# A change to a kernel

A Trainium2 kernel in raw Bass. Each change is traced through the code before it is run; then its result is given, and at the end why.

## The inputs

From the reference program:

~~~python
D_MODEL = 1024
BATCH = 1
SEQ = 512
DEPTH = 1
HEAD_DIM = 64
SB_WIDTH = D_MODEL // 2
N_HEADS_SB = SB_WIDTH // HEAD_DIM
DSA_WIDTH = D_MODEL // 2
N_HEADS_DSA = DSA_WIDTH // HEAD_DIM
KV_DIM = HEAD_DIM
IDX_HEADS = 8
IDX_DIM = 64
INDEX_TOPK_MAX = 256
BLOCK_Q = 128
REL_BUCKETS = 32
REL_MAX_DIST = 128
N_EXPERTS = 16
N_GROUPS = 4
EXPERTS_PER_GROUP = N_EXPERTS // N_GROUPS
TOP_K = 2
D_EXPERT = D_MODEL // 2
N_MOD = 6
EPS = 1e-6
IN_SIZES = [SB_WIDTH, SB_WIDTH, SB_WIDTH,
            DSA_WIDTH, KV_DIM, KV_DIM,
            IDX_HEADS * IDX_DIM, IDX_DIM, IDX_HEADS,
            D_MODEL, D_MODEL]
N_IN = int(sum(IN_SIZES))
IN_OFFSETS = [int(o) for o in np.cumsum(IN_SIZES)[:-1]]
kernel_name = "hybrid_stickbreak_dsa_grouped_moe_adaln"
_drawn_inputs = setup_inputs
def setup_inputs(seed: int = 0) -> dict:
    key = jax.random.key(seed)
    ks = jax.random.split(key, 20)
    f32 = jnp.float32
    nrm = lambda k, shape, s: jax.random.normal(k, shape, f32) * s
    return {
        "x": nrm(ks[0], (BATCH, SEQ, D_MODEL), 1.0),
        "c": nrm(ks[1], (BATCH, D_MODEL), 1.0),
        "w_ada": nrm(ks[2], (DEPTH, D_MODEL, N_MOD * D_MODEL), 0.5 * D_MODEL ** -0.5),
        "b_ada": nrm(ks[3], (DEPTH, N_MOD * D_MODEL), 0.02),
        "norm1_g": 1.0 + nrm(ks[4], (DEPTH, D_MODEL), 0.02),
        "w_in": nrm(ks[5], (DEPTH, D_MODEL, N_IN), D_MODEL ** -0.5),
        "q_norm_g": 1.0 + nrm(ks[6], (DEPTH, HEAD_DIM), 0.02),
        "k_norm_g": 1.0 + nrm(ks[7], (DEPTH, KV_DIM), 0.02),
        "rel_bias": nrm(ks[8], (REL_BUCKETS, N_HEADS_DSA), 0.5),
        "w_o_a": nrm(ks[9], (DEPTH, SB_WIDTH, D_MODEL), SB_WIDTH ** -0.5),
        "w_o_b": nrm(ks[10], (DEPTH, DSA_WIDTH, D_MODEL), DSA_WIDTH ** -0.5),
        "w_out": nrm(ks[11], (DEPTH, D_MODEL, D_MODEL), D_MODEL ** -0.5),
        "norm2_g": 1.0 + nrm(ks[12], (DEPTH, D_MODEL), 0.02),
        "router_w": nrm(ks[13], (D_MODEL, N_EXPERTS), D_MODEL ** -0.5),
        "router_b": nrm(ks[14], (N_EXPERTS,), 0.01),
        "w_gate": nrm(ks[15], (DEPTH, N_EXPERTS, D_MODEL, D_EXPERT), D_MODEL ** -0.5),
        "w_up": nrm(ks[16], (DEPTH, N_EXPERTS, D_MODEL, D_EXPERT), D_MODEL ** -0.5),
        "w_down": nrm(ks[17], (DEPTH, N_EXPERTS, D_EXPERT, D_MODEL), D_EXPERT ** -0.5),
    }
def setup_inputs(seed=0):
    import zlib
    import numpy as np
    out = dict(_drawn_inputs(seed))
    spreads = {}
    factors = {'norm1_g': 5.329,
     'q_norm_g': 8.0,
     'k_norm_g': 8.0,
     'rel_bias': 3.441,
     'norm2_g': 3.106,
     'router_b': 3.045}
    for name, (base, spread) in spreads.items():
        noise = np.random.default_rng([zlib.crc32(name.encode()), seed]).standard_normal(out[name].shape)
        drawn = base * np.exp(spread * noise) if base else spread * noise
        out[name] = __import__('jax').numpy.asarray(drawn.astype(out[name].dtype))
    for name, factor in factors.items():
        out[name] = (out[name] * factor).astype(out[name].dtype)
    return out
~~~

## The kernel

This version passes the check below. Parts that the changes do not touch are left out, as marked.

~~~python
from contextlib import ExitStack
import numpy as np
import concourse.bass as bass
from concourse import mybir
F32 = mybir.dt.float32
F32R = mybir.dt.float32r
BF16 = mybir.dt.bfloat16
I32 = mybir.dt.int32
ALU = mybir.AluOpType
ACT = mybir.ActivationFunctionType
AX = mybir.AxisListType
P = 128
D = 1024
S = 512
KD = D // P
NT = S // P
DH = 64
HEADS = 8
HW = HEADS * DH
TOPK = min(256, S // 4)
# ... lines 21 to 28 left out
SCALE = DH ** -0.5
# ... lines 30 to 34 left out
C_QA, C_KA, C_VA, C_QB = 0, HW, 2 * HW, 3 * HW
C_KVB = 4 * HW
C_QI = C_KVB + 2 * DH
# ... lines 38 to 56 left out
def hybrid_layer(nc, x, c, w_ada, b_ada, norm1_g, w_in, q_norm_g, k_norm_g, rel_bias, w_o_a, w_o_b,
                 w_out, norm2_g, router_w, router_b, w_gate, w_up, w_down, onehot, out):
    mod_d = nc.dram_tensor("mod_scratch", [2, 1, 2 * D], F32, kind="Internal").ap()
# ... lines 60 to 62 left out
    def at(name, shape, dt, kb):
        assert BASE + kb * 1024 + int(np.prod(shape[1:])) * (2 if dt == BF16 else 4) <= 229368
        return nc.alloc_sbuf_tensor_at(name, [P] + shape, dt, offset=BASE + int(kb * 1024))
# ... lines 66 to 74 left out
    qkn = at("qkn", [NT, 10, DH], F32, 112)
# ... lines 76 to 78 left out
    qaT = at("qaT", [4, S], F32, 128)
    kaT = at("kaT", [4, S], F32, 136)
    qiT = at("qiT", [4, S], F32, 144)
    qbT = at("qbT", [4, S], F32, 152)
    oaT = [at("oaT_hi", [4, S], F32R, 128), at("oaT_lo", [4, S], F32R, 136)]
    obT = [at("obT_hi", [4, S], F32R, 152), at("obT_lo", [4, S], F32R, 144)]
    va = at("va", [NT, HW], F32, 160)
    kiT = at("kiT", [S], F32, 168)
    kbT = at("kbT", [S], F32, 170)
# ... lines 88 to 91 left out
    acc = [at(f"acc{i}", [2 * D], F32, 174 + 8 * i) for i in range(2)]
    xT = at("xT", [KD, S], F32, 136)
    hfull = at("hfull", [4, S], F32, 190)
# ... lines 95 to 106 stand in the diff
    gate1 = at("gate1", [D], F32, 168)
# ... lines 108 to 145 left out
    ident = tiny("ident", [P])
    ones = tiny("ones", [P])
    slot_t = at("slot_t", [NT, N_EXP, 4], BF16, small[0])
    negones = tiny("negones", [P])
    negtri = tiny("negtri", [P])
    posm = at("posm", [NT, N_EXP], F32, small[0])
    before = tiny("before", [P])
    sc2c, sh2c, g2c, amp2c = (at(n, [KD], F32, small[0] + i / 32)
                                     for i, n in enumerate(("sc2c", "sh2c", "g2c", "amp2c")))
    identb = tiny("identb", [P], BF16)
    slot_w = at("slot_w", [N_EXP], F32, small[0])
    neg_ge = tiny("neg_ge", [P], BF16)
# ... lines 158 to 169 left out
    epsc = tiny("epsc", [1])
    wi = tiny("wi", [NT, HEADS])
    st = tiny("st", [NT, 10])
# ... lines 173 to 181 left out
    with ExitStack() as ctx:
        psum = ctx.enter_context(nc.psum_tensor("ps", [P, 8, 512], F32))
        ps = [psum[:, i, :] for i in range(8)]
        zt = [psum[:, 0:2, :], psum[:, 2:4, :]]
        sd = psum[:, 5:7, :]
        def sem(name):
            return ctx.enter_context(nc.semaphore(name))
# ... lines 189 to 191 left out
        chunks = []
        def add_w(name, pieces, nk=4):
            chunks.append((name, nk, pieces))
        def add_in(name, col):
            for h in range(2):
                add_w(name, [(0, 512, wk[h][:, :, col:col + 512])])
        ada = w_ada[0].rearrange("(k p) n -> k p n", p=P)
# ... lines 199 to 212 left out
        def add_mod(ks):
            n, a = P * len(ks), P * ks[0]
            step = KD // len(ks)
            for c0 in range(0, KD, step):
                rows = w_ada[0][P * c0:P * c0 + P * step].rearrange("(k p) n -> p k n", p=P)
                add_w("ad0", [(0, n, rows[:, :, D + a:D + a + n]), (n, 2 * n, rows[:, :, a:a + n])], step)
        for ks in PARTS:
            add_mod(ks)
# ... lines 221 to 232 stand in the diff
        N_PROJ = len(chunks)
# ... lines 234 to 246 left out
        first = {}
        for n, ch in enumerate(chunks):
            first.setdefault(ch[0], []).append(n)
        w_of = {}
        for n, ch in enumerate(chunks):
# ... lines 252 to 261 left out
        for n, ch in enumerate(chunks):
# ... lines 263 to 265 left out
        chunk_split = sem("chunk_split")
# ... lines 267 to 270 left out
        ld_toepA, ld_toepB, ld_x2, ld_g1, ld_r2, ld_g2 = (
            sem(n) for n in ("ld_toepA", "ld_toepB", "ld_x2", "ld_gate1", "ld_rows2", "ld_gate2"))
        ld_bada = {part: sem(f"ld_bada{part}") for part in (1, 2)}
        gate_ps, gate_sb, gate_sig = sem("gates_ps"), sem("gates_sb"), sem("gates_sig")
        st_bias, st_mod, st_out = sem("st_bias"), sem("st_mod"), sem("st_out")
# ... lines 276 to 280 left out
        bias_ps, bias_sb = sem("bias_ps"), sem("bias_sb")
        seg_ready = sem("seg_ready")
        evac = [sem("evac_low"), sem("evac_high")]
# ... lines 284 to 287 left out
        qk_var, qk_sd, qk_norm = sem("qk_var"), sem("qk_sd"), sem("qk_norm")
        z_ps, z_soft, sp_ready, sp_sum, s_ps, a_ready = (
# ... lines 290 to 295 stand in the diff
            sem(n) for n in ("l_ps", "l_sb", "p_exp", "p_norm", "pT_ps", "pT_sb"))
# ... lines 297 to 313 left out
        first_w_ps, first_w_ok, fetch_begun = sem("first_weights_ps"), sem("first_weights"), sem("first_fetch_begun")
# ... lines 315 to 322 stand in the diff
        seg_at = {name: n for n, (name, _, _) in enumerate(SEGS)}
        def seg_done(name, m):
            return 4 * seg_at[name] + m + 1
        def half_before(name):
            half = SEGS[seg_at[name]][1]
            return 4 * sum(1 for _, h, _ in SEGS[:seg_at[name]] if h == half)
        def bank(name, m):
            return ps[4 * SEGS[seg_at[name]][1] + m]
        used, n_used = [], 0
        for n, ch in enumerate(chunks):
# ... lines 333 to 339 left out
            else:
                n_used += 1
                used.append((w_used, n_used))
        HP = HEADS // 2
# ... lines 344 to 360 stand in the diff
            sp.dma_start(c_col[:, :], c[0].rearrange("(k p) -> p k", p=P),
                         allow_slow_non_contiguous=True).then_inc(ld_c, 16)
            def load(n):
                if raw_prev[n] is not None:
                    sp.wait_ge(chunk_split, raw_prev[n] + 1)
                name, nk, pieces = chunks[n]
                r = raw_slot[n]
                for a, b, src in pieces:
                    sp.dma_start(cols(raw[r], a, b, nk), src).then_inc(raw_in[r], 16)
# ... lines 370 to 425 left out
        def _(pool):
            n_chain = [0]
            def link(ins):
                n_chain[0] += 1
                ins.then_inc(pool_chain, 1)
                pool.wait_ge(pool_chain, n_chain[0])
# ... lines 432 to 457 left out
            pool.dma_start(qkg[:, 0:DH], q_norm_g.partition_broadcast(P).rearrange("p a d -> p (a d)")).then_inc(ld_small, 16)
            pool.dma_start(qkg[:, DH:2 * DH], k_norm_g.partition_broadcast(P).rearrange("p a d -> p (a d)")).then_inc(ld_small, 16)
# ... lines 460 to 462 left out
            for part in (1, 2):
                link(pool.memset(acc[part % 2][:, :], 0.0))
                pool.dma_start(acc[part % 2][0:1, :], b_ada[:, part * 2 * D:(part + 1) * 2 * D]).then_inc(ld_bada[part], 16)
            pool.wait_ge(bias_sb, 2)
            pool.dma_start(bias_d, bv_sb[0:HEADS, :]).then_inc(st_bias, 16)
# ... lines 468 to 486 stand in the diff
            pool.wait_ge(st_mod, 32)
            pool.dma_start(xres[:, :, :], x[0].rearrange("(t p) d -> p t d", p=P)).then_inc(ld_x2, 16)
            pool.dma_start(gate1[:, :], mod_d[0][:, 0:D].partition_broadcast(P).rearrange("p a d -> p (a d)")).then_inc(ld_g1, 16)
# ... lines 490 to 493 left out
            for dst, src in ((amp2r, mod_d[1][:, 0:D]), (shift2r, mod_d[0][:, D:2 * D])):
                pool.dma_start(dst[:, :], src.partition_broadcast(P).rearrange("p a d -> p (a d)")).then_inc(ld_rw2, 16)
            pool.wait_ge(seg_ready, seg_done("ob1", 3))
# ... lines 497 to 504 left out
            pool.dma_start(gate2[:, :], mod_d[1][:, D:2 * D].partition_broadcast(P).rearrange("p a d -> p (a d)")).then_inc(ld_g2, 16)
# ... lines 506 to 545 left out
        def _(pe):
            def split_ready(n):
                pe.wait_ge(chunk_split, n + 1)
# ... lines 549 to 551 left out
                return pe.matmul(o, a[0], b[0], start=False, stop=stop)
# ... lines 553 to 568 stand in the diff
                            xs = slice(0, S) if stationary else slice(P * m, P * m + P)
                            xx = tuple(part[:, kk, xs] for part in X)
                            if stationary:
# ... lines 572 to 589 stand in the diff
            pe.wait_ge(ld_bg, 32)
            pe.matmul(ps[7][:, 256:256 + 3 * KD], bgrow[0:3 * KD, :], ident[0:3 * KD, 0:3 * KD], start=True, stop=True
# ... lines 592 to 598 left out
            H = (act_hi, act_lo)
            def keep_clock(n, o, cols):
                for _ in range(n):
                    pe.matmul(o, ident[:, :], iota[:, :].unsqueeze(1).broadcast_to([P, cols, P]), start=False, stop=False,
                              skip_group_check=True)
            def mq_part(u):
# ... lines 605 to 617 left out
                b0 = bank("misc", 0)
# ... lines 619 to 643 left out
                for m in range(4):
# ... lines 645 to 650 left out
                    if m == 3 and final:
                        pe.wait_ge(bias_sb, 1)
# ... lines 653 to 657 left out
                    if final:
                        last.then_inc(seg_ready, 1)
# ... lines 660 to 666 left out
                    last = x_turned(tt, k, k)
# ... lines 668 to 708 stand in the diff
                if hp:
                    pe.wait_ge(oa_sp, hp)
                for i in range(NT):
                    for r in range(2):
                        o = DH * r
                        a = P * hp + o
# ... lines 715 to 738 stand in the diff
                while n_fill[0] < min(end, 128):
                    t = n_fill[0]
                    n_fill[0] += 1
                    b, kk = t // 8, t % 8
                    n = first[f"g{b // 2}"][0]
                    s_ = spl_slot[w_of[n]]
                    if kk == 0:
                        if b:
                            pe.wait_ge(gate_sb, b)
                        split_ready(n)
                    a = 256 * kk + P * (b % 2)
                    last = three(ps[7][:, :], (w_hi[s_][:, a:a + P], w_lo[s_][:, a:a + P]),
                                 (act_hi[:, kk, :], act_lo[:, kk, :]), kk == 0, kk == 7)
                    if kk == 7:
                        last.then_inc(gate_ps, 1)
            for m, (hp, i) in enumerate(STEPS):
                if m:
# ... lines 756 to 769 stand in the diff
            def logits(p):
                i, hp = UNITS[p]
# ... lines 772 to 792 left out
            def av_b(i, g):
# ... lines 794 to 797 left out
                for b in range(i + 1):
                    for r in range(2):
                        o = DH * r
                        heads = pT[n % 2][:, b, :].rearrange("p (e r s) -> p e r s", e=2, r=2)[:, :, r, :]
# ... lines 802 to 812 stand in the diff
                    if p == 0:
                        pe.wait_ge(oa_sp, HP)
                    turn(p)
                    if p + 2 < len(UNITS):
# ... lines 817 to 822 left out
            pe.wait_ge(l_sb, len(UNITS))
            seg("oa0", oaT)
            pe.wait_ge(pT_sb, 2 * len(UNITS))
# ... lines 826 to 1043 left out
        def _(act):
            n_chain = [0]
            def link(ins):
                n_chain[0] += 1
                ins.then_inc(act_chain, 1)
                act.wait_ge(act_chain, n_chain[0])
# ... lines 1050 to 1071 left out
            def h_high(u):
                act.wait_ge(mod1_sb, u + 1)
                for k in PARTS[u]:
                    src = xT[:, k, :] if k else ps[0][:, :]
# ... lines 1076 to 1078 left out
                    act.activation(hfull[:, k % 4, :], src, ACT.Identity, bias=mod1[:, 0, k:k + 1],
                                   scale=mod1[:, 1, k:k + 1]).then_inc(h_full, 1)
                    act.wait_ge(h_full, k + 1)
                    act.activation(act_hi[:, k, :], hfull[:, k % 4, :], ACT.Copy).then_inc(hT_hi, 1)
# ... lines 1083 to 1096 left out
            def seg_copy(name, dst, scale=1.0):
                half = SEGS[seg_at[name]][1]
# ... lines 1099 to 1112 stand in the diff
                act.wait_ge(seg_ready, seg_done("misc", 1 + r))
                kv = bank("misc", 1 + r)[:, 0:2 * KVW].rearrange("p (t n) -> p t n", t=2)
                rows = slice(2 * r, 2 * r + 2)
                for c_ in range(2):
                    act.activation(vb[:, rows, DH * c_:DH * c_ + DH], kv[:, :, DH:2 * DH], ACT.Copy)
                    act.activation(qkn[:, rows, 8 + c_, :], kv[:, :, 0:DH], ACT.Copy)
                act.activation(wi[:, rows, :], kv[:, :, 2 * DH:KVW], ACT.Copy).then_inc(evac[1], 1 + r)
            for m in range(4):
                act.wait_ge(seg_ready, seg_done("qb", m))
# ... lines 1122 to 1156 stand in the diff
                act.wait_ge(z_ps, m + 1)
# ... lines 1158 to 1162 left out
                act.activation(t, t, ACT.Ln, bias=1.0).then_inc(z_soft, 1)
            def weights(m):
# ... lines 1165 to 1168 left out
                act.activation(ab[i][:, :, :], zt[m % 2][:, :, 0:S - P * i], ACT.Exp).then_inc(a_ready, 1)
            def oa_high(hp):
                act.wait_ge(oa_ps, hp + 1)
                act.activation(oaT[0][:, hp, :], ps[4][:, :], ACT.Copy).then_inc(oa_hi, 1)
            n_gate = [0]
            def gate_rows(triples):
                while n_gate[0] < min(triples // 8, 16):
                    b = n_gate[0]
                    n_gate[0] += 1
                    act.wait_ge(gate_ps, b + 1)
                    g = g_a if b < KD else g_b
                    act.activation(g[:, b % KD, :], ps[7][:, :], ACT.Copy).then_inc(gate_sb, 1)
                    if b % 2:
                        high(next(todo))
            soft(0)
            soft(1)
# ... lines 1185 to 1201 stand in the diff
                i, hp = UNITS[p]
                w = P * (i + 1)
                act.wait_ge(l_sb, p + 1)
                for r in range(2):
                    c_ = 2 * (p % 2) + r
                    act.activation(lrow[p % 2][:, r, 0:w], lrow[p % 2][:, r, 0:w], ACT.Exp, scale=-1.0,
                                   bias=nmax[:, c_:c_ + 1],
                                   accum_out=rsum[:, c_:c_ + 1]).then_inc(p_exp, 1)
            def pT_copy(p):
# ... lines 1211 to 1214 left out
                for r in range(2):
                    h = 2 * hp + r
                    act.wait_ge(pT_ps, 2 * p + r + 1)
                    act.activation(pT[n % 2][:, 0:i + 1, P * (h % 4):P * (h % 4) + P],
                                   ps[4 + r][:, 0:P * (i + 1)].rearrange("p (b s) -> p b s", b=i + 1), ACT.Copy
                                   ).then_inc(pT_sb, 1)
            def ob_high(n):
                i, g = n // 2, n % 2
# ... lines 1223 to 1228 stand in the diff
            for p in range(len(UNITS)):
                gate_rows(FILL_B[p] - 2)
                if p + 1 < len(UNITS):
# ... lines 1232 to 1361 left out
        def _(dve):
            n_chain = [0]
            def link(ins):
                n_chain[0] += 1
                ins.then_inc(dve_chain, 1)
                dve.wait_ge(dve_chain, n_chain[0])
# ... lines 1368 to 1386 left out
            def raw_chunks(count):
                for _ in range(count):
                    n = next(todo, None)
                    if n is not None:
                        low(n) if n in w_of else ada_step(n)
# ... lines 1392 to 1463 left out
            raw_chunks(1)
            for r in range(2):
# ... lines 1466 to 1476 stand in the diff
                link(dve.tensor_tensor(qkn[:, tt], qkn[:, tt], st[:, tt, :].unsqueeze(2).broadcast_to([P, 10, DH]), ALU.mult))
            dve.wait_ge(ld_small, 64)
            for tt in range(NT):
                dve.tensor_tensor(qkn[:, tt, 0:8], qkn[:, tt, 0:8],
                                  qkg[:, 0:DH].unsqueeze(1).broadcast_to([P, 8, DH]), ALU.mult)
# ... lines 1482 to 1496 stand in the diff
                    return
                dve.wait_ge(s_ps, m + 1)
                t = sp_tile(hp, i)
                dve.tensor_tensor(t[:, :, P:], t[:, :, P:], sp_tile(hp, i + 1)[:, :, :], ALU.add).then_inc(sp_sum, 1)
            def oa_low(hp):
# ... lines 1502 to 1527 stand in the diff
                    a, r = rounds.pop(0)
                    sc = score[(a - 1) % 2][:, 0:P * (a + 1)]
                    if r == 0:
                        dve.wait_ge(score_cut, a)
# ... lines 1532 to 1538 stand in the diff
            n_gate = [0]
            def gate_splits(triples):
                while n_gate[0] < min(triples // 8, 16):
                    b = n_gate[0]
# ... lines 1543 to 1562 stand in the diff
                i, hp = UNITS[p]
# ... lines 1564 to 1567 left out
                if p == 0:
                    dve.wait_ge(ld_toepA, 16)
# ... lines 1570 to 1579 left out
            def normal(p):
# ... lines 1581 to 1586 left out
                dve.tensor_tensor(t, t, rsum[:, c_:c_ + 2].unsqueeze(2).broadcast_to([P, 2, w]), ALU.mult).then_inc(p_norm, 1)
            def ob_low(n):
# ... lines 1589 to 1591 left out
                dve.tensor_tensor(obT[1][at_], ps[6][:, 0:2 * P].rearrange("p (e s) -> p e s", e=2),
# ... lines 1593 to 1598 stand in the diff
                if p + 1 < len(UNITS):
# ... lines 1600 to 1609 stand in the diff
                half, k = int(name[2]), {"a": 0, "b": 1}[name[1]]
                dve.wait_ge(gate_sig, 2 * half + k + 1)
                for m in range(4):
                    j = 4 * half + m
                    dve.wait_ge(seg_ready, seg_done(name, m))
                    t = (g_a, g_b)[k][:, j, :]
                    dve.tensor_tensor(t, bank(name, m)[:, :], t, ALU.mult).then_inc(evac[k], 1)
                    if k:
                        dve.wait_ge(evac[1], half_before(name) + m + 1)
                        dve.tensor_tensor(g_a[:, j, :], g_a[:, j, :], t, ALU.add).then_inc(merged_ok, 1)
# ... lines 1620 to 1899 left out
~~~

## The check

Each version is built for the chip and then run in the instruction-level simulator with its race detector on. The run must end, and the outputs must be finite and agree with the reference within bounds. A version can fail by a data race, a semaphore race, a deadlock, NaN or inf, wrong values, a read of memory that it has not written, or a refusal by the build. The simulator fills memory that was never written with NaN and refuses most reads of bytes that still belong to an earlier tile.

## Change 1, to the kernel above

~~~diff
--- before.py
+++ after.py
@@ -95,12 +95,13 @@
     accm = [at(f"accm{i}", [S], F32, 198 + 2 * i) for i in range(2)]
     junk1 = [at(f"junk1{i}", [D], F32, 144 + 4 * i) for i in range(2)]
     bgrow = at("bgrow", [P], F32, 135)
-    modrow = at("modrow", [2 * D], F32, 190)
+    modrow = [at(f"modrow{i}", [512], F32, 193 + 2 * i) for i in range(2)]
     qk_sq = at("qk_sq", [NT, 10, DH], F32, 152)
     sp_late = [[at(f"sp{i}{b}", [2, S - P * i], F32, 174 + b * 3 + (i == 2)) for b in range(2)] for i in (2, 3)]
     sp_soon = [at(f"sp{i}", [2, S - P * i], F32, 180 + 4 * i) for i in range(2)]
     ab = [at(f"ab{i}", [2, S - P * i], F32, 187 + (0, 4, 7, 9)[i]) for i in range(NT)]
-    rel = at("relu_tmp", [2, S], F32, 197)
+    rel = at("relu_tmp", [2, S], F32, 198)
+    rel_early = [at(f"relu_early{i}", [2, 3 * P], F32, (190, 198)[i]) for i in range(2)]
     lrow = [at(f"lrow{i}", [2, S], F32, 182 + 4 * i) for i in range(2)]
     pT = [at("pT0", [NT, S], F32, 190), at("pT1", [NT, S], F32, 160)]
     etmp = [at(f"etmp{i}", [S], F32, 198 + 2 * i) for i in range(2)]
@@ -221,12 +222,12 @@
             add_mq(ks)
         N_EARLY = len(chunks)
         mod1_last = [n for n, ch in enumerate(chunks) if ch[0] == "ad0" and chunks[n + 1][0] == "mq"]
+        add_in("qi", C_QI)
+        add_in("ka", C_KA)
         add_in("qa", C_QA)
-        add_in("ka", C_KA)
-        add_in("qi", C_QI)
         add_in("va", C_VA)
         mixed, rest = chunks[:N_EARLY], ada_list
-        for ch, n in zip(chunks[N_EARLY:], (0, 0, 4, 4, 3, 5, 0, 0)):
+        for ch, n in zip(chunks[N_EARLY:], (0, 0, 2, 3, 5, 6, 0, 0)):
             mixed += rest[:n] + [ch]
             rest = rest[n:]
         chunks = mixed
@@ -290,6 +291,8 @@
             sem(n) for n in ("z_ps", "z_soft", "sp_ready", "sp_sums", "s_ps", "a_ready"))
         oa_ps, oa_hi, oa_sp = sem("oa_ps"), sem("oa_hi"), sem("oa_sp")
         side_ps, side_sb = sem("side_ps"), sem("side_sb")
+        early_ps, early_sb = sem("early_side_ps"), sem("early_side_sb")
+        ada_ps, ada_sb = sem("ada_ps"), sem("ada_sb")
         score_ok, score_cut = sem("score_ok"), sem("score_cut")
         mask_ready = sem("mask_ready")
         l_ps, l_sb, p_exp, p_norm, pT_ps, pT_sb = (
@@ -315,8 +318,7 @@
         rows_in = [sem("rows_in_even"), sem("rows_in_odd")]
         e_in = [sem(f"expert_in{i}") for i in range(E_RAW)]
         e_top, e_split, e_used = sem("expert_hi"), sem("expert_split"), sem("expert_used")
-        SEGS = [("misc", 1, None), ("qb", 0, False), ("qa", 1, True), ("ada1", 0, None),
-                ("ka", 1, True), ("ada2", 1, None), ("qi", 0, True), ("va", 1, False)]
+        SEGS = [("misc", 1, None), ("qb", 0, False), ("qi", 0, True), ("ka", 1, True), ("qa", 0, True), ("va", 1, False)]
         for half in range(2):
             SEGS += [(f"oa{half}", 0, True), (f"ob{half}", 1, True)]
         SEGS += [("wo0", 0, False), ("wo1", 1, False)]
@@ -344,17 +346,15 @@
         STEPS = [(hp, i) for hp in range(HP) for i in range(NT - 1, -1, -1)]
         def sp_tile(hp, i):
             return sp_late[i - 2][hp % 2] if i >= 2 else sp_soon[i]
-        side_a = [[] for _ in STEPS]
-        side_b = [[] for _ in STEPS]
-        for n in range(3 * HP):
-            side_a[1 + n].append(("idx", 1 + n // HP, n % HP))
-        for n in range(3):
-            side_b[1 + n].append(("tr", n, 0))
-        SIDE = [t for a, b in zip(side_a, side_b) for t in a + b]
-        SIDE_TR = 1 + max(n for n, t in enumerate(SIDE) if t[0] == "tr")
+        N_TURN = 3
+        EARLY_SIDE = [("tr", n, 0) for n in range(N_TURN)] + [("idx", 1 + n // HP, n % HP) for n in range(2 * HP)]
+        SIDE_AT = 2
+        ADA_AT = SIDE_AT + len(EARLY_SIDE)
+        N_SIDE = HP
         UNITS = [(i, hp) for i in range(NT) for hp in range(HP)]
         FILL_A = [0] + [4 * m for m in range(1, len(STEPS))]
-        FILL_B = [4 * (len(STEPS) - 1) + 4 * (p + 1) for p in range(len(UNITS))]
+        FILL_T = 4 * (len(STEPS) - 1) + 6
+        FILL_B = [FILL_T + 4 * (p + 1) for p in range(len(UNITS))]
         block = ctx.enter_context(nc.Block())
         @block.sync
         def _(sp):
@@ -468,19 +468,20 @@
             def toep_load(half, signal):
                 pool.dma_start(toep[half][:, :, :], bass.AP(tensor=bias_d.tensor, offset=1 + 4 * half * BIAS_LEN,
                                                             ap=[[1, P], [BIAS_LEN, 4], [1, S]])).then_inc(signal, 16)
-            pool.wait_ge(evac[0], half_before("ada1") + 4)
-            pool.dma_start(mod_d[0], modrow[0:1, :]).then_inc(st_mod, 16)
-            pool.wait_ge(evac[1], half_before("ada2") + 4)
-            pool.dma_start(mod_d[1], modrow[0:1, :]).then_inc(st_mod, 16)
-            for i in range(1, NT):
+            def cut_future(i):
                 pool.wait_ge(score_ok, HEADS * i)
                 cut = score[(i - 1) % 2][:, P * i:P * i + P]
                 pool.affine_select(out=cut, in_=cut, compare_op=ALU.is_ge, fill=FUTURE, base=0,
                                    pattern=[[-1, P]], channel_multiplier=1).then_inc(score_cut, 1)
-                if i == 2:
-                    pool.wait_ge(st_bias, 16)
-                    pool.wait_ge(side_ps, SIDE_TR)
-                    toep_load(0, ld_toepA)
+            cut_future(1)
+            cut_future(2)
+            for part in range(2):
+                pool.wait_ge(ada_sb, part + 1)
+                pool.dma_start(mod_d[part][0].rearrange("(j n) -> j n", j=4), modrow[part][0:P:32, :]).then_inc(st_mod, 16)
+            pool.wait_ge(st_bias, 16)
+            pool.wait_ge(early_ps, N_TURN)
+            toep_load(0, ld_toepA)
+            cut_future(3)
             pool.wait_ge(s_ps, len(STEPS))
             toep_load(1, ld_toepB)
             pool.wait_ge(l_sb, len(UNITS))
@@ -553,16 +554,16 @@
             def wpart(w, k, n0, n1):
                 s_ = spl_slot[w]
                 return (w_hi[s_][:, 512 * k + n0:512 * k + n1], w_lo[s_][:, 512 * k + n0:512 * k + n1])
-            def seg(name, X, between=None):
+            def seg(name, X, between=None, after=None):
                 stationary = SEGS[seg_at[name]][2]
-                if half_before(name):
-                    pe.wait_ge(evac[SEGS[seg_at[name]][1]], half_before(name))
                 raws = first[name]
                 for ci, n in enumerate(raws):
                     split_ready(n)
                     if ci and between:
                         between()
                     for m in range(4):
+                        if ci == 0 and half_before(name):
+                            pe.wait_ge(evac[SEGS[seg_at[name]][1]], half_before(name) - 3 + m)
                         for k in range(4):
                             kk = 4 * ci + k
                             go, end = ci == 0 and k == 0, ci == len(raws) - 1 and k == 3
@@ -572,18 +573,24 @@
                                 last = three(bank(name, m)[:, :], wpart(w_of[n], k, P * m, P * m + P), xx, go, end)
                             else:
                                 last = three(bank(name, m)[:, :], xx, wpart(w_of[n], k, 0, 512), go, end)
+                            if k == 1 and after:
+                                after(8 * ci + 2 * m)
                         if ci == len(raws) - 1:
                             last.then_inc(seg_ready, 1)
                         elif m == 3:
                             last.then_inc(w_used, 1)
-            def ada_seg(part):
-                name = f"ada{part}"
-                if half_before(name):
-                    pe.wait_ge(evac[SEGS[seg_at[name]][1]], half_before(name))
-                pe.wait_ge(chunk_split, first[name][-1] + 1)
-                for m in range(4):
-                    pe.matmul(bank(name, m)[:, :], ones[:, :], acc[part % 2][:, 512 * m:512 * m + 512],
-                              start=True, stop=True).then_inc(seg_ready, 1)
+                        if after:
+                            after(8 * ci + 2 * m + 1)
+            def ada_sums(part):
+                pe.wait_ge(chunk_split, first[f"ada{part}"][-1] + 1)
+                if part == 1:
+                    pe.wait_ge(early_sb, len(EARLY_SIDE) - 1)
+                else:
+                    pe.wait_ge(early_sb, len(EARLY_SIDE))
+                for j in range(4):
+                    last = pe.matmul(ps[2 + 2 * part][32 * j:32 * j + 32, :], ones[:, 0:32],
+                                     acc[part % 2][:, 512 * j:512 * j + 512], start=True, stop=True)
+                last.then_inc(ada_ps, 1)
             pe.wait_ge(early_ok, 1)
             def x_turned(tt, k, dst):
                 return pe.transpose(ps[dst][:, P * tt:P * tt + P], xres[:, tt, P * k:P * k + P], ident[:, :])
@@ -668,41 +675,67 @@
             last.then_inc(xT_ps, 1)
             for u in range(len(PARTS)):
                 mq_part(u)
-            pe.wait_ge(bias_sb, 2)
-            seg("qa", H)
-            ada_seg(1)
-            seg("ka", H)
-            seg("qi", H, lambda: ada_seg(2))
             def head(t, h, c0, c1):
                 o = DH * (h % 2)
                 return t[o:o + DH, h // 2, c0:c1]
+            def early_side(n):
+                kind, a, hp = EARLY_SIDE[n]
+                b0 = 4 + 2 * (n % 2)
+                if n == 0:
+                    pe.wait_ge(qk_norm, 1)
+                    pe.wait_ge(evac[1], half_before("va"))
+                elif n >= 2:
+                    pe.wait_ge(early_sb, n - 1)
+                if kind == "idx":
+                    for r in range(2):
+                        last = pe.matmul(ps[b0 + r][:, 0:P * (a + 1)], head(qiT, 2 * hp + r, P * a, P * a + P),
+                                         kiT[DH * r:DH * r + DH, 0:P * (a + 1)], start=True, stop=True)
+                else:
+                    for q in range(2 if a < 2 else 1):
+                        t = 2 * a + q
+                        for tt in range(NT):
+                            last = pe.transpose(ps[b0 + q][:, P * tt:P * tt + P],
+                                                qkn[:, tt, 2 * t:2 * t + 2].rearrange("p h d -> p (h d)"), ident[:, :])
+                last.then_inc(early_ps, 1)
+            def beside_qa(half_group):
+                if SIDE_AT <= half_group < ADA_AT:
+                    early_side(half_group - SIDE_AT)
+                elif ADA_AT <= half_group < ADA_AT + 2:
+                    ada_sums(half_group - ADA_AT + 1)
+            seg("qi", H)
+            pe.wait_ge(bias_sb, 2)
+            seg("ka", H)
+            seg("qa", H, None, beside_qa)
             def z(m):
                 hp, i = STEPS[m]
                 if m >= 2:
                     pe.wait_ge(a_ready, m - 1)
                 for r in range(2):
-                    last = pe.matmul(zt[m % 2][:, r, 0:S - P * i], head(kaT, 2 * hp + r, P * i, P * i + P),
-                                     head(qaT, 2 * hp + r, P * i, S), start=True, stop=False, skip_group_check=True)
+                    pe.matmul(zt[m % 2][:, r, 0:S - P * i], head(kaT, 2 * hp + r, P * i, P * i + P),
+                              head(qaT, 2 * hp + r, P * i, S), start=True, stop=False, skip_group_check=True)
+                for r in range(2):
+                    last = pe.matmul(zt[m % 2][:, r, 0:P], identb[:, :], neg_ge[:, :], start=False, stop=False,
+                                     skip_group_check=True)
                 last.then_inc(z_ps, 1)
             def z_ahead():
                 pe.wait_ge(evac[0], half_before("oa0"))
                 z(0)
                 z(1)
+            pe.wait_ge(early_sb, len(EARLY_SIDE))
+            pe.wait_ge(ada_sb, 2)
             seg("va", H, z_ahead)
             def suffix(m):
                 hp, i = STEPS[m]
                 pe.wait_ge(sp_ready, m + 1)
                 for r in range(2):
-                    pe.matmul(zt[m % 2][:, r, 0:S - P * i], negtri[:, :], sp_tile(hp, i)[:, r, :], start=False, stop=False,
-                              skip_group_check=True)
+                    last = pe.matmul(zt[m % 2][:, r, 0:S - P * i], negtri[:, :], sp_tile(hp, i)[:, r, :], start=False,
+                                     stop=(i == NT - 1), skip_group_check=True)
                 if NT - 1 - i >= 2:
                     pe.wait_ge(sp_sum, 2 * hp + NT - 2 - i)
-                for r in range(2):
-                    if i < NT - 1:
-                        pe.matmul(zt[m % 2][:, r, P:S - P * i], negones[:, :], sp_tile(hp, i + 1)[:, r, :],
-                                  start=False, stop=False, skip_group_check=True)
-                    last = pe.matmul(zt[m % 2][:, r, 0:P], identb[:, :], neg_ge[:, :], start=False, stop=True,
-                                     skip_group_check=True)
+                if i < NT - 1:
+                    for r in range(2):
+                        last = pe.matmul(zt[m % 2][:, r, P:S - P * i], negones[:, :], sp_tile(hp, i + 1)[:, r, :],
+                                         start=False, stop=True, skip_group_check=True)
                 last.then_inc(s_ps, 1)
             def av_a(hp):
                 pe.wait_ge(a_ready, NT * (hp + 1))
@@ -715,24 +748,12 @@
                         last = pe.matmul(ps[4][o:o + DH, P * i:S], va[:, i, a:a + DH], ab[i][:, r, :], start=(i == 0),
                                          stop=(i == NT - 1), skip_group_check=True)
                 last.then_inc(oa_ps, 1)
-            n_side = [0]
-            def side_task(kind, a, hp):
-                n = n_side[0]
-                n_side[0] += 1
-                if n:
-                    pe.wait_ge(side_sb, n)
-                if kind == "idx":
-                    for r in range(2):
-                        last = pe.matmul(sd[:, r, 0:P * (a + 1)], head(qiT, 2 * hp + r, P * a, P * a + P),
-                                         kiT[DH * r:DH * r + DH, 0:P * (a + 1)], start=True, stop=True,
-                                         skip_group_check=True)
-                else:
-                    pe.wait_ge(qk_norm, 1)
-                    for q in range(2 if a < 2 else 1):
-                        t = 2 * a + q
-                        for tt in range(NT):
-                            last = pe.transpose(sd[:, q, P * tt:P * tt + P],
-                                                qkn[:, tt, 2 * t:2 * t + 2].rearrange("p h d -> p (h d)"), ident[:, :])
+            def side_task(hp):
+                if hp:
+                    pe.wait_ge(side_sb, hp)
+                for r in range(2):
+                    last = pe.matmul(sd[:, r, :], head(qiT, 2 * hp + r, S - P, S), kiT[DH * r:DH * r + DH, :],
+                                     start=True, stop=True, skip_group_check=True)
                 last.then_inc(side_ps, 1)
             n_fill = [0]
             def gates_to(end):
@@ -756,14 +777,12 @@
                     gates_to(FILL_A[m] - 2)
                 if 1 <= m < len(STEPS) - 1:
                     z(m + 1)
-                for t in side_a[m]:
-                    side_task(*t)
+                if 1 <= m <= N_SIDE:
+                    side_task(m - 1)
                 gates_to(FILL_A[m])
                 if i == NT - 1 and hp:
                     av_a(hp - 1)
                 suffix(m)
-                for t in side_b[m]:
-                    side_task(*t)
                 if m == 0:
                     pe.wait_ge(evac[1], half_before("ob0"))
             AVB = {2 * n + 2: (n // 2, n % 2) for n in range(2 * NT)}
@@ -802,11 +821,12 @@
                         last = pe.matmul(ps[6][o:o + DH, 0:2 * P].rearrange("p (e s) -> p e s", e=2),
                                          vb[:, b, o:o + DH], heads, start=(b == 0), stop=(b == i), skip_group_check=True)
                 last.then_inc(ob_ps, 1)
+            gates_to(FILL_T)
             pe.wait_ge(a_ready, len(STEPS))
             logits(0)
             logits(1)
             av_a(HP - 1)
-            pe.wait_ge(side_sb, len(SIDE))
+            pe.wait_ge(side_sb, N_SIDE)
             for p in range(len(UNITS) + 1):
                 if p < len(UNITS):
                     gates_to(FILL_B[p] - 2)
@@ -1099,14 +1119,24 @@
                 for m in range(4):
                     act.wait_ge(seg_ready, seg_done(name, m))
                     act.activation(dst[:, m, :], bank(name, m)[:, :], ACT.Copy, scale=scale).then_inc(evac[half], 1)
-            def mod_rows(part):
-                name = f"ada{part}"
-                if part == 2:
-                    act.wait_ge(st_mod, 16)
-                for m in range(4):
-                    act.wait_ge(seg_ready, seg_done(name, m))
-                    act.activation(modrow[0:1, 512 * m:512 * m + 512], bank(name, m)[0:1, :], ACT.Copy
-                                   ).then_inc(evac[SEGS[seg_at[name]][1]], 1)
+            def mod_row(part):
+                act.wait_ge(ada_ps, part)
+                act.activation(modrow[part - 1][:, :], ps[2 + 2 * part][:, :], ACT.Copy).then_inc(ada_sb, 1)
+            def early_side(n):
+                kind, a, hp = EARLY_SIDE[n]
+                act.wait_ge(early_ps, n + 1)
+                b0 = 4 + 2 * (n % 2)
+                if kind == "idx":
+                    q = n - N_TURN
+                    if q >= 2:
+                        act.wait_ge(score_ok, 2 * (q - 1))
+                    act.activation(rel_early[q % 2][:, :, 0:P * (a + 1)], psum[:, b0:b0 + 2, 0:P * (a + 1)], ACT.Relu
+                                   ).then_inc(early_sb, 1)
+                elif a < 2:
+                    act.activation(qbT[:, 2 * a:2 * a + 2, :], psum[:, b0:b0 + 2, :], ACT.Copy, scale=SCALE
+                                   ).then_inc(early_sb, 1)
+                else:
+                    act.activation(kbT[:, :], ps[b0][:, :], ACT.Copy).then_inc(early_sb, 1)
             act.wait_ge(seg_ready, seg_done("misc", 0))
             act.activation(kiT[:, :], bank("misc", 0)[:, :], ACT.Copy).then_inc(evac[1], 1)
             for r in range(2):
@@ -1122,35 +1152,38 @@
                 act.activation(qkn[:, m, 0:8, :].rearrange("p h d -> p (h d)"), bank("qb", m)[:, :], ACT.Copy
                                ).then_inc(evac[0], 1)
             high(next(todo))
-            act.wait_ge(st_bias, 16)
+            act.wait_ge(qk_var, 1)
+            act.activation(st[:, :, :], st[:, :, :], ACT.Sqrt, bias=epsc[:, 0:1], scale=1.0 / DH).then_inc(qk_sd, 1)
             high(next(todo))
-            seg_copy("qa", qaT, SCALE)
+            seg_copy("qi", qiT)
             high(next(todo))
-            mod_rows(1)
             high(next(todo))
             seg_copy("ka", kaT)
+            for n in range(5):
+                early_side(n)
             high(next(todo))
-            mod_rows(2)
+            for n in range(5, 8):
+                early_side(n)
             high(next(todo))
-            act.wait_ge(qk_var, 1)
-            act.activation(st[:, :, :], st[:, :, :], ACT.Sqrt, bias=epsc[:, 0:1], scale=1.0 / DH).then_inc(qk_sd, 1)
-            seg_copy("qi", qiT)
+            early_side(8)
+            act.wait_ge(st_bias, 16)
+            def qa_copy(m):
+                act.wait_ge(seg_ready, seg_done("qa", m))
+                act.activation(qaT[:, m, :], bank("qa", m)[:, :], ACT.Copy, scale=SCALE).then_inc(evac[0], 1)
+            qa_copy(0)
+            early_side(9)
+            qa_copy(1)
+            early_side(10)
+            mod_row(1)
+            qa_copy(2)
+            mod_row(2)
+            qa_copy(3)
             high(next(todo))
             act.preload_act_table_set("natural_log_exp_and_others")
-            n_side = [0]
-            def side_task(kind, a, hp):
-                n = n_side[0]
-                n_side[0] += 1
-                act.wait_ge(side_ps, n + 1)
-                if kind == "idx":
-                    k = HP * (a - 1) + hp
-                    if k:
-                        act.wait_ge(score_ok, 2 * k)
-                    act.activation(rel[:, :, 0:P * (a + 1)], sd[:, :, 0:P * (a + 1)], ACT.Relu).then_inc(side_sb, 1)
-                elif a < 2:
-                    act.activation(qbT[:, 2 * a:2 * a + 2, :], sd[:, :, :], ACT.Copy, scale=SCALE).then_inc(side_sb, 1)
-                else:
-                    act.activation(kbT[:, :], sd[:, 0, :], ACT.Copy).then_inc(side_sb, 1)
+            def side_task(hp):
+                act.wait_ge(side_ps, hp + 1)
+                act.wait_ge(score_ok, 2 * HEADS + 2 * hp)
+                act.activation(rel[:, :, :], sd[:, :, :], ACT.Relu).then_inc(side_sb, 1)
             def soft(m):
                 hp, i = STEPS[m]
                 t = sp_tile(hp, i)[:, :, :]
@@ -1185,17 +1218,16 @@
             high(next(todo))
             seg_copy("va", va)
             act.wait_ge(st_mod, 32)
+            act.wait_ge(score_ok, 2 * HEADS)
             for m, (hp, i) in enumerate(STEPS):
                 if m:
                     gate_rows(FILL_A[m] - 2)
                     if m + 1 < len(STEPS):
                         soft(m + 1)
-                for t in side_a[m]:
-                    side_task(*t)
+                if 1 <= m <= N_SIDE:
+                    side_task(m - 1)
                 gate_rows(FILL_A[m])
                 weights(m)
-                for t in side_b[m]:
-                    side_task(*t)
                 if hp and i == 2:
                     oa_high(hp - 1)
             def exps(p):
@@ -1223,6 +1255,7 @@
                 act.wait_ge(ob_ps, n + 1)
                 act.activation(obT[0][:, 2 * g:2 * g + 2, P * i:P * i + P],
                                ps[6][:, 0:2 * P].rearrange("p (e s) -> p e s", e=2), ACT.Copy).then_inc(ob_hi, 1)
+            gate_rows(FILL_T)
             oa_high(HP - 1)
             exps(0)
             act.wait_ge(score_ok, 3 * HEADS)
@@ -1466,11 +1499,13 @@
                 n_ = (512, BIAS_LEN - 512)[r]
                 dve.wait_ge(bias_ps, r + 1)
                 dve.tensor_copy(bv_sb[0:HEADS, 512 * r:512 * r + n_], ps[7][0:HEADS, 0:n_]).then_inc(bias_sb, 1)
-            raw_chunks(first["va"][0] - N_EARLY - 1)
-            dve.wait_ge(evac[0], half_before("ada1"))
+            raw_chunks(first["ka"][0] - N_EARLY)
+            dve.wait_ge(evac[0], half_before("qi"))
+            dve.wait_ge(evac[1], half_before("ka"))
             qv = qkn[:, :, :, :].rearrange("p t h d -> p (t h d)")
             link(dve.tensor_tensor(qk_sq[:, :, :, :].rearrange("p t h d -> p (t h d)"), qv, qv, ALU.mult))
             dve.tensor_reduce(st[:, :, :], qk_sq[:, :, :, :], AX.X, ALU.add).then_inc(qk_var, 1)
+            raw_chunks(first["ka"][1] - first["ka"][0])
             dve.wait_ge(qk_sd, 1)
             link(dve.reciprocal(st[:, :, :], st[:, :, :]))
             for tt in range(NT):
@@ -1482,15 +1517,13 @@
                 last = dve.tensor_tensor(qkn[:, tt, 8:10], qkn[:, tt, 8:10],
                                          qkg[:, DH:2 * DH].unsqueeze(1).broadcast_to([P, 2, DH]), ALU.mult)
             last.then_inc(qk_norm, 1)
-            raw_chunks(3)
+            raw_chunks(first["qa"][1] - first["ka"][1])
             def softplus(m):
                 hp, i = STEPS[m]
                 t = sp_tile(hp, i)
                 dve.wait_ge(z_soft, m + 1)
-                link(dve.scalar_tensor_tensor(out=t[:, :, :], in0=zt[m % 2][:, :, 0:S - P * i], scalar=0.0, in1=t[:, :, :],
-                                              op0=ALU.max, op1=ALU.add))
-                dve.tensor_tensor(t[:, :, 0:P], t[:, :, 0:P], before[:, :].unsqueeze(1).broadcast_to([P, 2, P]), ALU.mult
-                                  ).then_inc(sp_ready, 1)
+                dve.scalar_tensor_tensor(out=t[:, :, :], in0=zt[m % 2][:, :, 0:S - P * i], scalar=0.0, in1=t[:, :, :],
+                                         op0=ALU.max, op1=ALU.add).then_inc(sp_ready, 1)
             def sums(m):
                 hp, i = STEPS[m]
                 if i not in (1, 2):
@@ -1502,26 +1535,29 @@
                 dve.wait_ge(oa_hi, hp + 1)
                 dve.tensor_tensor(oaT[1][:, hp, :], ps[4][:, :], oaT[0][:, hp, :].bitcast(F32), ALU.subtract
                                   ).then_inc(oa_sp, 1)
-            n_side, rounds = [0], []
-            def side_task(kind, a, hp):
-                n = n_side[0]
-                n_side[0] += 1
-                if kind == "tr":
-                    return
+            rounds = []
+            def score_heads(a, hp, src):
                 k = HEADS * (a - 1) + 2 * hp
                 w = P * (a + 1)
                 sc = score[(a - 1) % 2][:, 0:w]
-                dve.wait_ge(side_sb, n + 1)
                 for r in range(2):
                     h = 2 * hp + r
                     if h == 0:
-                        dve.tensor_scalar(sc, rel[:, r, 0:w], wi[:, a, h:h + 1], None, ALU.mult).then_inc(score_ok, 1)
+                        dve.tensor_scalar(sc, src[:, r, 0:w], wi[:, a, h:h + 1], None, ALU.mult).then_inc(score_ok, 1)
                     else:
-                        dve.scalar_tensor_tensor(out=sc, in0=rel[:, r, 0:w], scalar=wi[:, a, h:h + 1], in1=sc,
+                        dve.scalar_tensor_tensor(out=sc, in0=src[:, r, 0:w], scalar=wi[:, a, h:h + 1], in1=sc,
                                                  op0=ALU.mult, op1=ALU.add).then_inc(score_ok, 1)
                     dve.wait_ge(score_ok, k + r + 1)
                 if hp == HP - 1:
                     rounds.extend((a, r) for r in range(TOPK // 8))
+            def early_side(q):
+                _, a, hp = EARLY_SIDE[N_TURN + q]
+                dve.wait_ge(early_sb, N_TURN + q + 1)
+                score_heads(a, hp, rel_early[q % 2])
+            def side_task(hp):
+                assert all(a != 1 for a, _ in rounds)
+                dve.wait_ge(side_sb, hp + 1)
+                score_heads(3, hp, rel)
             def topk_rounds(count):
                 while count and rounds:
                     count -= 1
@@ -1532,7 +1568,7 @@
                     link(dve.max(m8[r % 2][:, :], sc))
                     link(dve.match_replace(sc, m8[r % 2][:, :], sc, TAKEN))
                     if r == TOPK // 8 - 1:
-                        dve.wait_ge(side_ps, SIDE_TR)
+                        dve.wait_ge(early_ps, N_TURN)
                         dve.tensor_scalar(masks[:, a, 0:P * (a + 1)], sc, TAKEN, BIG_NEG, ALU.not_equal, ALU.mult
                                           ).then_inc(mask_ready, 1)
                         dve.wait_ge(mask_ready, a)
@@ -1543,20 +1579,28 @@
                     n_gate[0] += 1
                     if b % 2:
                         raw_chunks(1)
+            early_side(0)
+            early_side(1)
+            raw_chunks(1)
+            for q in range(2, 5):
+                early_side(q)
+            raw_chunks(1)
+            for q in range(5, 8):
+                early_side(q)
+            topk_rounds(TOPK // 8)
+            raw_chunks(1)
             softplus(0)
             for m, (hp, i) in enumerate(STEPS):
                 if m + 1 < len(STEPS):
                     softplus(m + 1)
                 if m == 0:
                     raw_chunks(1)
-                for t in side_a[m]:
-                    side_task(*t)
+                if 1 <= m <= N_SIDE:
+                    side_task(m - 1)
                 gate_splits(FILL_A[m])
-                topk_rounds(2)
+                topk_rounds(1)
                 sums(m)
-                topk_rounds(2 if m < 8 else 1)
-                for t in side_b[m]:
-                    side_task(*t)
+                topk_rounds(1)
                 if hp and i == 1:
                     oa_low(hp - 1)
             def rows(p):
@@ -1593,6 +1637,7 @@
                                   obT[0][at_].bitcast(F32), ALU.subtract).then_inc(ob_sp, 1)
             dve.wait_ge(a_ready, len(STEPS))
             dve.wait_ge(oa_ps, HP)
+            assert not rounds
             rows(0)
             oa_low(HP - 1)
             for p in range(len(UNITS)):
@@ -1600,10 +1645,8 @@
                     rows(p + 1)
                 normal(p)
                 gate_splits(FILL_A[-1] if p == 0 else FILL_B[p - 1])
-                topk_rounds(0 if p < 4 else 2)
                 if p >= 3 and p % 2:
                     ob_low((p - 3) // 2)
-            assert not rounds
             gate_splits(128)
             ob_low(2 * NT - 1)
             def gated(name):
~~~

### Trace

1. Hunks in order.
- Memory: `modrow` becomes two [512] tiles at 193 and 195. `rel` moves to 198. `rel_early` is new at 190 and 198.
- Chunk order becomes qi, ka, qa, va, with ada counts (0,0,2,3,5,6,0,0).
- Semaphores `early_ps`, `early_sb`, `ada_ps`, `ada_sb` are new. `SEGS` loses ada1 and ada2; qi and qa are on half 0, ka and va on half 1.
- `EARLY_SIDE` replaces most of the side tasks. `FILL_T` is new and `FILL_B` shifts.
- Pool: `cut_future` order, two mod DMAs from `modrow[part][0:P:32, :]`, `toep_load(0)` waits `early_ps`.
- PE: per-bank evac waits in `seg`, an `after` hook, `ada_sums` into ps[4] and ps[6], `early_side` into banks 4-7, mask matmul moved into `z`.
- ACT: `mod_row`, `early_side`, `qa_copy`, moved st_bias and Sqrt.
- DVE: raw_chunks counts, `score_heads`, mask multiply dropped, top-k earlier.

2. Memory overlaps. `rel_early[0]` is [2,384] F32, 3072 bytes: 190 to 193 KB. `modrow` covers 193 to 197. Both lie under `hfull` (190-198) and partly under `ab` (187-197). Could `weights` write `ab` while they are live? ACT runs `act.wait_ge(st_mod, 32)` and `act.wait_ge(score_ok, 2 * HEADS)` before the STEPS loop, so the DMAs and all DVE reads of `rel_early` are over. `rel` shares 198 with `rel_early[1]`; the same score_ok wait covers that.

3. Chunks. The ada counts sum to 16, as the old 4+4+3+5 did. Offsets from N_EARLY: qi 0,1; ada 2,3; ka0 4; ada 5-7; ka1 8; ada 9-13; qa0 14; ada 15-20; qa1 21; va 22,23. If the left-out lines have used up N_EARLY chunks, DVE takes 1, then 4 (through ka0), 4 (through ka1), 13 (through qa1), then va0, va1, g0 one by one. The old code reached g0 at the same place. ACT has seven `high` calls in both versions over this stretch. The split slot count is left out, so that part of the slot pressure stays open.

4. Per-bank waits in `seg`. qi: half_before 4, waits 1,2,3,4; qb copies banks 0..3 in order. ka: misc raises evac[1] to 1 (bank 4), 2 (bank 5), 4 (bank 6); waits 1..4 fit. qa: waits 5..8 against the qi copies. va: waits 9-12 minus 4, that is 5..8, against ka, already met; the early work in banks 4-7 is covered by `pe.wait_ge(early_sb, len(EARLY_SIDE))` and `pe.wait_ge(ada_sb, 2)`. All close.

5. `beside_qa`. half_group runs 0..15. EARLY_SIDE has 3 + 8 = 11 entries, so ADA_AT = 13. early n sits at half_group n+2: n=0 at 2, n=3 (first idx) at 5, n=10 at 12; `ada_sums(1)` at 13, `ada_sums(2)` at 14. At half_group 5 only evac[0] >= 7 has been waited for by `seg`; does idx read qiT too soon? early_side(0) waited evac[1] >= 8, the ka copies, which ACT does after all qi copies. That closes it.

6. Banks of `early_side`: `b0 = 4 + 2 * (n % 2)`. n=0: 4,5. n=1: 6,7. n=2: 4. n=8: 4,5. n=9: 6,7. n=10: 4,5. For n >= 2, PE waits early_sb n-1, meaning entry n-2 is copied, the last user of the same pair. n=10 waits 9, so n=8 is out. Good.

7. `ada_sums`: `ps[2 + 2 * part]`. part 1 is ps[4]; part 2 is ps[6]. Waits: part 1 takes `early_sb, len(EARLY_SIDE) - 1` = 10, part 2 takes 11. early_sb = 10 means n=0..9 were copied. The last user of ps[4] is n=10, because 10 is even. So is n=10 copied before `ada_sums(1)` overwrites bank 4? The wait for 10 does not say so. It covers n=9, the user of banks 6 and 7, of which part 2 writes 6. The two thresholds are on the wrong parts.

8. Search for another edge. PE: early_side(10) at half_group 12 (k==1 of m=2), then k=2,3 of that group, then `ada_sums(1)` at 13. Its other wait is `chunk_split, first["ada1"][-1] + 1`, which DVE raises, met before qa1 by the chunk order. ci is 1, so `seg` makes no evac wait. ACT: after early_side(9) it does `qa_copy(1)`, then early_side(10), which waits early_ps 11 and score_ok 2*(7-1) = 12, then reads `psum[:, 4:6, 0:384]`. The PE needs nothing later than early_side(9) from ACT. No printed line orders the ACT read before the PE write.

9. Effect. The four matmuls write ps[4] columns 0..511 on partitions 0-127 with start=True; ACT Relu reads ps[4] columns 0..383 for head r=0 of hp=3, a=2. Both use the same bytes of one bank, on two engines. The Trainium skill's PSUM page says such an overlap in one bank and quadrant raises PSUM_COLLISION, and that software must guard by bank. If PE goes first, the index scores for query block 2 become ada sums. The detector needs only the missing order.

10. The remaining places.
- The output at partitions 0/32/64/96 with M=32 is a legal column tile by the TensorE page, and `first_mm` clears only that quadrant. The DMA steps 32 partitions in dim 0, giving [4,512] on both sides.
- `mod_row(1)` waits ada_ps 1; ACT then runs mod_row(2) on ps[6], whose last reader n=9 was waited for.
- rel_early reuse: q waits score_ok 2*(q-1), matching the DVE reads of q-2.
- DVE early_side(q) waits early_sb q+4, which is entry q+3; correct.
- ACT against PE around half_groups 9-12: qa_copy(0) needs m=0 done before half_group 9; early 9 needs early_sb 8; early 10 needs early_sb 9. No cycle appears.
- `z` now adds the mask before softplus, so masked columns give about zero and the dropped multiply by `before` is not missed.
- The st_bias wait now comes after the qi and ka copies; bv_sb's place is left out, so nothing is concluded.
- score[0] for a=3 follows a=1's sixteen rounds on DVE.

11. Weighing. The one firm fault is `ada_sums(1)` writing ps[4] without waiting for the copy of EARLY_SIDE entry 10 out of banks 4 and 5. It is unordered on every schedule, so the race report should come before any wrong value. The open points (bv_sb, slot count) are weaker. The forecast is a data race in PSUM bank 4.

Verdict before the run: it fails with a data race (chance of passing: 6 in 100).

### Result

The version failed with a data race.

~~~text
PsumBankConflict: PSUM bank conflict (core 0): Activation READ(ps) and the earlier PE WRITE(ps) both use PSUM bank 4, partitions 0-31, and nothing orders them: the earlier instruction is PE instruction #590 and engine Activation is only synchronized with PE instructions through #583.
Prior Instruction I-2126 :  PE Matmult wait:S[early_side_sb]>=10 out=[dt.float32@ps_set+2048:[[4096, 32], [1, 512]]] in=[dt.float32@acc1_89_set:[[2048, 128], [1, 512]], dt.float32@ones_161_set:[[128, 128], [1, 32]]] start_tensor_calc=True stop_tensor_calc=True tile_size=(128, 32) tile_position=(0, 0) 
Current Instruction I-5495 : ACT Activation wait:S[score_ok]>=12 out=[dt.float32@relu_early1_112_set:[[768, 128], [1, 768]]] in=[dt.float32@ps_set+2048:[[4096, 128], [512, 2], [1, 384]], 0, 1, 0] func=ActivationFunctionType.Relu  update:S[early_side_sb]++1
~~~

## Trying a fix

Step 7 found it: PE's Matmult waits `early_side_sb` >= 10, yet Activation's Relu reads bank 4, synchronized only through PE #583, not #590. Even n use bank 4, odd n bank 6. Exchanging `ada_sums` banks fits both thresholds without delaying PE; `mod_row` must follow.

~~~diff
--- before.py
+++ after.py
@@ -589,5 +589,5 @@
                     pe.wait_ge(early_sb, len(EARLY_SIDE))
                 for j in range(4):
-                    last = pe.matmul(ps[2 + 2 * part][32 * j:32 * j + 32, :], ones[:, 0:32],
+                    last = pe.matmul(ps[8 - 2 * part][32 * j:32 * j + 32, :], ones[:, 0:32],
                                      acc[part % 2][:, 512 * j:512 * j + 512], start=True, stop=True)
                 last.then_inc(ada_ps, 1)
@@ -1122,5 +1122,5 @@
             def mod_row(part):
                 act.wait_ge(ada_ps, part)
-                act.activation(modrow[part - 1][:, :], ps[2 + 2 * part][:, :], ACT.Copy).then_inc(ada_sb, 1)
+                act.activation(modrow[part - 1][:, :], ps[8 - 2 * part][:, :], ACT.Copy).then_inc(ada_sb, 1)
             def early_side(n):
                 kind, a, hp = EARLY_SIDE[n]
~~~

Part 1 now writes bank 6 after count 10, which includes entry 9's copy; part 2 writes bank 4 after count 11, which includes entry 10's. Both readers move with the writers, and `va` still waits for both. No wait changes, so no new cycle comes from the patch. The risk left is a fault the race hid, such as slot pressure in left-out lines or the mask moved into `z`; it looks modest. Chance of passing: 86 in 100.

The patched version passed the check.

The pass confirms that the exchanged banks order both writes after the copies they need; it does not isolate either edit, and the patched version was not run on a chip. The patch cures the fault: both thresholds stay and each now fits its bank, so no wait is added and nothing of the change is given up. Raising part 1's threshold to 11 was another place, which would have made its sums wait for entry 10's copy.

## Why change 1 failed

A count guards a PSUM bank only if reaching it proves complete the copy made by that bank's last reader; here, a count that ends one entry earlier proves the other pair free. The need for an order between two engines on one bank is in the message and in the Trainium skill's PSUM page, which says the hardware does not arbitrate. Before the change, `ada_seg` waited for `half_before(name)` on its half's `evac`, and side tasks began only after those segments. A chip would be harmed whenever the two accesses overlap, or whenever the sums land before the Relu reads; how often was not run.

The trace in hindsight. Step 7 decided it, with step 8 excluding any other edge. Step 9 puts the effect too widely: only the term of head 6 in query block 2's scores would be taken from the ada sums. In step 2 the word "partly" is wrong: `rel_early[0]` and both `modrow` tiles lie wholly within `ab`'s 187 to 197, and the waits that it names cover that as well. Recounted, and holding: 11 entries, `ada_sums(1)` at half group 13, chunk offsets 0 to 23, sixteen top-k rounds. The patched version keeps the lines behind the doubts of steps 3 and 10, the split slot count and the later st_bias wait, so its pass settles both for the simulator only. The remark on the dropped mask multiply rested on the values of `neg_ge`, which are left out; the same pass supports it.

To carry over. When work sharing alternating PSUM bank pairs is followed by a new writer, find the last entry that used that writer's own bank and check that the wait counts that entry's copy, not only the one before it, or that another edge orders that copy before the new write.
